# A change to a kernel

A Trainium2 kernel in raw Bass. Each change is traced through the code before it is run; then its result is given, and at the end why.

## The inputs

From the reference program:

~~~python
D_MODEL = 1024
BATCH = 1
SEQ = 1024
DEPTH = 1
CHUNK = 64
Q_BLOCK = 128
HEAD_DIM = 64
N_HEADS_FOX = 8
N_HEADS_DSA = 8
IDX_HEADS = 8
IDX_DIM = 64
TOPK_MAX = 256
ROPE_THETA = 10000.0
N_GROUPS = 4
EXPERTS_PER_GROUP = 8
N_EXPERTS = N_GROUPS * EXPERTS_PER_GROUP
TOP_K_INNER = 2
D_EXPERT = 512
EPS = 1e-6
W_FOX = N_HEADS_FOX * HEAD_DIM
W_DSA = N_HEADS_DSA * HEAD_DIM
IN_SPLITS = (W_FOX, W_FOX, W_FOX, N_HEADS_FOX,
             W_DSA, HEAD_DIM, HEAD_DIM,
             IDX_HEADS * IDX_DIM, IDX_DIM, IDX_HEADS,
             D_MODEL, D_MODEL)
IN_COLS = 3 * W_FOX + N_HEADS_FOX + W_DSA + 2 * HEAD_DIM + IDX_HEADS * IDX_DIM + IDX_DIM + IDX_HEADS + 2 * D_MODEL
N_ATTN_HEADS = 8
N_DELTA_HEADS = 8
ATTN_WIDTH = N_ATTN_HEADS * HEAD_DIM
DELTA_WIDTH = N_DELTA_HEADS * HEAD_DIM
MIX_WIDTH = ATTN_WIDTH + DELTA_WIDTH
DILATED_BRANCHES = ((128, 1), (512, 4), (2048, 16))
PAD_UNIT = 2048
N_BUCKETS = 32
MAX_DISTANCE = 2048
CONV_WIDTH = 4
NEG_INF = -1e30
def setup_inputs(seed=0):
    out = dict(first_inputs(seed))
    for name, value in second_inputs(seed + 1).items():
        if name != "x":
            out[name + "_2"] = value
    return out
def setup_inputs(seed=0):
    import zlib
    import numpy as np
    out = dict(_drawn_inputs(seed))
    spreads = {}
    factors = {'ada_b': 2.975,
     'norm1_g': 5.06,
     'norm2_g': 2.759,
     'b_gate': 8.0,
     'qn_fox': 8.0,
     'kn_fox': 8.0,
     'qn_dsa': 8.0,
     'kn_dsa': 8.0,
     'router_b_grp': 8.0,
     'router_b_exp': 8.0,
     'norm_attn_g_2': 4.325,
     'rel_bias_2': 3.257,
     'delta_norm_g_2': 8.0,
     'norm_ffn_g_2': 3.701}
    for name, (base, spread) in spreads.items():
        noise = np.random.default_rng([zlib.crc32(name.encode()), seed]).standard_normal(out[name].shape)
        drawn = base * np.exp(spread * noise) if base else spread * noise
        out[name] = __import__('jax').numpy.asarray(drawn.astype(out[name].dtype))
    for name, factor in factors.items():
        out[name] = (out[name] * factor).astype(out[name].dtype)
    return out
~~~

## The kernel

This version passes the check below. Parts that the changes do not touch are left out, as marked.

~~~python
from contextlib import ExitStack, contextmanager
import numpy as np
import concourse.bass as bass
from concourse import mybir
P = 128
S = 1024
D = 1024
NT = S // P
KD = D // P
H = 8
DH = 64
W = H * DH
CH = 512
EPS = 1e-6
NEG = -1e30
FIRST_CHUNKS = 2 * D // CH
C_FQ, C_FK, C_FV, C_FLOG = 0, W, 2 * W, 3 * W
# ... lines 18 to 22 left out
C_IW = C_IK + DH
C_GATE = C_IW + H
# ... lines 25 to 40 left out
        self.eng, self.sem, self.count, self.base = eng, sem, 0, 0
# ... lines 42 to 47 left out
        self.base = i * per_turn
    def leave(self, turns):
        assert self.count == self.entered + self.per_turn, self.count - self.entered
        self.base = 0
# ... lines 52 to 61 left out
    for sem in g.sems:
        nc.release_semaphore(sem)
    g.sems.clear()
def rows(dram):
    return dram.rearrange("(t p) n -> p t n", p=P)
def row_bcast(vec, n):
    return vec.rearrange("(a n) -> a n", a=1).broadcast_to([P, n])
def row_sums(nc, row, w, cT, c):
    for half in range(2):
# ... lines 71 to 77 left out
        last = nc.tensor.matmul(out[:, j:j + 1], row[:, j * P:(j + 1) * P], pick[:, :], start=True, stop=True)
    return last
def modulation(nc, g):
    NJ = 6 * D // P
    with stage(nc, g) as ctx:
        sb = lambda name, shape, dt=F32: ctx.enter_context(nc.sbuf_tensor(name, shape, dt))
        pb = lambda name, shape: ctx.enter_context(nc.psum_tensor(name, shape, F32))
        w = [sb(f"ada{n}", [P, KD, CH]) for n in range(FIRST_CHUNKS)]
        row = [sb(f"mod_row{b}", [P, CH]) for b in range(2)]
        vec_rows = sb("vec_rows", [6 * KD, P])
        bias_rows = [sb(f"bias_rows{b}", [NJ, P]) for b in range(2)]
        biasT, cT = g.biasT, g.cT
# ... lines 90 to 92 left out
        small = g.sem("mod_small")
# ... lines 94 to 96 left out
        summed, row_copied, turned = g.sem("mod_summed"), g.sem("mod_row_copied"), g.sem("mod_turned")
        picked = g.sem("mod_picked")
        smalls = [(g.ident[:, :], g.d["c_ident"]), (bias_rows[0][:, :], g.d["ada_b"][0].rearrange("(r p) -> r p", p=P)),
                  (bias_rows[1][:, :], g.d["b_ada_2"][0].rearrange("(r p) -> r p", p=P))]
# ... lines 101 to 138 left out
        def _(dve):
# ... lines 140 to 151 left out
    sb = lambda name, shape: ctx.enter_context(nc.sbuf_tensor(name, shape, F32))
# ... lines 153 to 155 left out
    def sem(name):
        g.sems.append(nc.alloc_semaphore(name))
        return g.sems[-1]
    g.sem = sem
# ... lines 160 to 162 left out
    g.biasT, g.cT = sb("biasT", [P, 96]), sb("cT", [P, 2 * KD])
# ... lines 164 to 166 left out
    g.chain = lambda eng: Chain(eng, g.sem(f"chain{nc.next_id()}"))
    return g
def sparse_columns(nc, g, x_dram, hT, dqT, dkT, iqT, ikT, dv, wi, scratch, space, aT):
    G = H + 1
    HF = DH // 2
    REST = 3 * DH + H
    with stage(nc, g) as ctx:
        sb = lambda n, shape, dt=F32: ctx.enter_context(nc.sbuf_tensor("sc_" + n, shape, dt))
        bank = [ctx.enter_context(nc.psum_tensor(f"sc_bank{b}", [P, CH], F32)) for b in range(8)]
# ... lines 176 to 184 left out
        sem = lambda n: g.sem("sc_" + n)
        x_loaded = [sem(f"x_loaded{b}") for b in range(2)]
        squared, scaled, x_flipped, normed, gained = (sem(n) for n in ("squared", "scaled", "x_flipped", "normed", "gained"))
        rest_loaded, dq_loaded, iq_loaded, small = sem("rest_loaded"), sem("dq_loaded"), sem("iq_loaded"), sem("small")
# ... lines 189 to 195 left out
        smalls = [(pos_i[:, :, :], g.d["positions"][0].rearrange("(t p u) -> p t u", p=P, u=1)), (inv[:, :], row_bcast(g.d["c_inv"], HF))]
# ... lines 197 to 201 left out
        def _(sp):
            def load_x(t):
                sp.dma_start(x[t % 2][:, :], rows(x_dram)[:, t, :]).then_inc(x_loaded[t % 2], 16)
# ... lines 205 to 215 left out
            w, w_vector = side_buffers(space, aT)
# ... lines 217 to 220 left out
        def _(pe):
# ... lines 222 to 228 left out
            def product(t, w, to, loaded, count, copied, done):
# ... lines 230 to 262 left out
        def _(act):
# ... lines 264 to 317 left out
        def _(dve):
# ... lines 319 to 385 left out
def side_work():
    columns = [C_FQ, C_FK, C_FV] + list(range(C_GATE, N1, CH))
    vectors = list(range(FIRST_CHUNKS * CH, 6 * D, CH))
    logs = [("log", 0, t) for t in range(NT)]
    tasks = []
# ... lines 391 to 393 left out
    tasks = logs + tasks
# ... lines 395 to 411 left out
def load_vector(nc, g, eng, w, n):
    c = side_work()[1][n]
    eng.dma_start(w, g.d["ada_w"][0].rearrange("(k p) n -> p k n", p=P)[:, :, c:c + CH]).then_inc(g.vector_loaded, 16)
def choose(nc, g, iqT, ikT, mask, hT, wi, space, aT):
    HALF = [slice(0, DH), slice(DH, P)]
    with stage(nc, g) as ctx:
        sb = lambda n, shape, dt=F32: ctx.enter_context(nc.sbuf_tensor("ch_" + n, shape, dt))
# ... lines 419 to 422 left out
        w, w_vector = side_buffers(space, aT)
        w_log = sb("w_log", [P, KD, H])
        OUTS = 4
        out = [sb(f"out{b}", [P, CH]) for b in range(OUTS)]
        side_ps = [ctx.enter_context(nc.psum_tensor(f"ch_side{b}", [P, CH], F32)) for b in range(2)]
        row = [sb(f"row{b}", [P, CH]) for b in range(2)]
# ... lines 429 to 431 left out
        rectified, used = g.sem("ch_rectified"), g.sem("ch_used")
# ... lines 433 to 448 stand in the diff
                if i in turn_behind and turn_behind[i] + 1 < len(vectors):
                    sp.wait_ge(weighed, 4 * (turn_behind[i] + 1))
                    load_vector(nc, g, sp, w_vector, turn_behind[i] + 1)
        @block.tensor
        def _(pe):
            def side(i, kind, n, t):
                if i >= 2:
                    pe.wait_ge(side_copied, i - 1)
                if kind == "log":
                    pe.wait_ge(log_loaded, 16)
                    by, width = w_log, H
                else:
                    pe.wait_ge(g.columns_loaded[n % 2], 16 * (n // 2 + 1))
                    by, width = w[n % 2], CH
# ... lines 463 to 465 left out
            def turn(k):
                pe.wait_ge(weighed, 4 * (k + 1))
                if k == 0:
                    pe.wait_ge(one_set, 1)
                row_columns(nc, mod_ps[:, 4 * k:4 * k + 4], row[k % 2], one).then_inc(turned, 1)
# ... lines 471 to 490 left out
        def _(act):
            def side(i, kind, n, t):
                act.wait_ge(side_done, i + 1)
                c, width = (C_FLOG, H) if kind == "log" else (columns[n], CH)
# ... lines 495 to 502 stand in the diff
                if u >= 2:
# ... lines 504 to 507 left out
                for kind, n, tile in shares[u]:
                    side(i, kind, n, tile)
                    i += 1
            for kind, n, tile in left:
                side(i, kind, n, tile)
                i += 1
            for b in range(OUTS):
# ... lines 515 to 533 stand in the diff
            def gather(t, p):
                u = (t - first) * (H // 2) + p
# ... lines 536 to 552 left out
            for t in range(first, NT):
                w = (t + 1) * P
                sc = score[t % 2][:, 0:w]
                dve.wait_ge(used, H * (t - first + 1))
# ... lines 557 to 563 left out
            dve.wait_ge(turned, len(vectors))
            cols = slice(FIRST_CHUNKS * CH // P, 6 * D // P)
            chain(nc.vector.tensor_tensor(g.modT[:, cols], mod_ps[:, 0:4 * len(vectors)], g.biasT[:, cols], ALU.add))
def attending(nc, g, dqT, dkT, dv, mask, space, dsa, aT):
    PAIRS = H // 2
    HALF = [slice(0, DH), slice(DH, P)]
    with stage(nc, g) as ctx:
        sb = lambda n, shape, dt=F32: ctx.enter_context(nc.sbuf_tensor("ad_" + n, shape, dt))
# ... lines 572 to 580 left out
        lf, tmp, before = (space[:, 13 * D + 3 * P + n * NT * H:13 * D + 3 * P + (n + 1) * NT * H].rearrange("p (t h) -> p t h", h=H) for n in range(3))
# ... lines 582 to 591 left out
        sem = lambda n: g.sem("ad_" + n)
        qk_loaded, v_loaded, lf_loaded, small = sem("qk_loaded"), sem("v_loaded"), sem("lf_loaded"), sem("small")
# ... lines 594 to 597 left out
        biased, logged, f_ready, cumulated, lined, ones_set = (sem(n) for n in ("biased", "logged", "f_ready", "cumulated", "lined", "ones_set"))
        scored, reduced, exped = [sem(f"scored{a}") for a in range(2)], sem("reduced"), sem("exped")
        flipped, copied = sem("flipped"), [sem(f"copied{b}") for b in range(2)]
        weighted, inverted, taken = sem("weighted"), sem("inverted"), sem("taken")
        units = [(fox, t, p) for fox in (False, True) for t in range(NT) for p in range(PAIRS)]
        U, DSA = len(units), NT * PAIRS
# ... lines 604 to 628 left out
        out_v = g.d["w_out"][0].rearrange("(k p) n -> p k n", p=P)
        smalls = [(tri[:, :], g.d["c_tri"]), (f_bias[:, :], row_bcast(g.d["b_fgt"][0], H)), (causal[:, :], g.d["c_causal"])]
# ... lines 631 to 633 left out
        def _(sp):
            def load_plain(t):
                if t >= 2:
                    sp.wait_ge(restored, PAIRS * (t - 1))
                sp.dma_start(plain[t % 2], g.d["decay_line"][:, t * P:(t + 1) * P].unsqueeze(0).broadcast_to([P, H, P])).then_inc(plain_loaded[t % 2], 16)
            sp.dma_start(lf[:, :, :], rows(g.d["proj1"])[:, :, C_FLOG:C_FLOG + H]).then_inc(lf_loaded, 16)
            for dst, src in smalls:
                sp.dma_start(dst, src).then_inc(small, 16)
            sp.dma_start(qk, rows(g.d["proj1"])[:, :, C_FQ:C_FQ + 2 * W]).then_inc(qk_loaded, 16)
            sp.dma_start(v, rows(g.d["proj1"])[:, :, C_FV:C_FV + W]).then_inc(v_loaded, 16)
            sp.wait_ge(line_stored, 16)
# ... lines 645 to 660 stand in the diff
            for t in range(NT):
# ... lines 662 to 665 left out
            for t in range(NT):
                nc.gpsimd.tensor_tensor(by_head(qk[:, t, :]), by_head(qk[:, t, :]), q_stat[:, t, :].unsqueeze(2).broadcast_to([P, 2 * H, DH]), ALU.mult).then_inc(normed, 1)
            def mask_block(t):
                pool.wait_ge(plain_loaded[t % 2], 16 * (t // 2 + 1))
                nc.gpsimd.tensor_tensor(decay[:, :, t * P:(t + 1) * P], plain[t % 2], causal[:, :].unsqueeze(1).broadcast_to([P, H, P]), ALU.add).then_inc(masked, 1)
            pool.wait_ge(small, 16 * len(smalls))
# ... lines 672 to 679 left out
        def _(pe):
# ... lines 681 to 774 left out
        def _(act):
# ... lines 776 to 822 left out
        def _(dve):
# ... lines 824 to 844 left out
            def result(T):
                fox, t, _ = units[T * PAIRS]
# ... lines 847 to 849 left out
                first = 0 if fox else PAIRS
# ... lines 851 to 856 left out
            for u in range(U):
# ... lines 858 to 869 left out
                if u == U_BIAS:
                    dve.wait_ge(lf_loaded, 16)
                    TT(lf[:, :, :], lf[:, :, :], f_bias[:, :].unsqueeze(1).broadcast_to([P, NT, H]), ALU.add).then_inc(biased, 1)
# ... lines 873 to 897 left out
                    dve.sem_inc(turned_copied[0], 1)
# ... lines 899 to 906 stand in the diff
        dkT, v, wi = sb("dkT", [P, S]), sb("v", [P, NT, DH]), sb("wi", [P, NT, H])
        dqT = dsa[:, 0:H // 2 * S].rearrange("p (h s) -> p h s", s=S)
        mask = dsa[:, H // 2 * S:H // 2 * S + mask_offset(NT)]
        with ExitStack() as inner:
            hT = space[:, 0:KD * S].rearrange("p (k s) -> p k s", s=S)
            iqT = space[:, KD * S:KD * S + H // 2 * S].rearrange("p (h s) -> p h s", s=S)
            ikT = inner.enter_context(nc.sbuf_tensor("at_ikT", [P, S], F32))
            sparse_columns(nc, g, x_dram, hT, dqT, dkT, iqT, ikT, v, wi, mask, space, aT)
            choose(nc, g, iqT, ikT, mask, hT, wi, space, aT)
        attending(nc, g, dqT, dkT, v, mask, space, dsa, aT)
NG, EG, NE, F = 4, 8, 32, 512
# ... lines 918 to 920 left out
def joining(nc, g, space, dsa, aT):
# ... lines 922 to 924 left out
    with stage(nc, g) as ctx:
        sb = lambda n, shape, dt=F32: ctx.enter_context(nc.sbuf_tensor("jn_" + n, shape, dt))
        bank = [ctx.enter_context(nc.psum_tensor(f"jn_bank{b}", [P, CH], F32)) for b in range(8)]
# ... lines 928 to 935 stand in the diff
        w = sb("w", [P, KD, R])
# ... lines 937 to 959 left out
        for t in range(NT):
            chunk_at["first", t] = len(chunk_at)
            if t % 2 == 1:
                chunk_at["second", t] = len(chunk_at)
        turns = {t: [n for (_, at), n in chunk_at.items() if at == t - 1 or (t == 2 and at == 0)] for t in range(2, NT + 2)}
        EARLY = NT - 2
        logit_bank = lambda t: bank[5] if t < EARLY else bank[2 + t - EARLY]
# ... lines 967 to 976 stand in the diff
        to_exp, from_exp = sem("to_exp"), sem("from_exp")
        onehot, counted, iota, ranked = sem("onehot"), sem("counted"), sem("iota"), sem("ranked")
        picked, owned, owners, placed, weighted, told, valued, tabled, owners_at, sorted_ = (sem(n) for n in ("picked", "owned", "owners", "placed", "weighted", "told", "valued", "tabled", "owners_at", "sorted"))
# ... lines 980 to 982 left out
        smalls = [(w[:, :, 0:NG], g.d["router_w_grp"][0].rearrange("(k p) n -> p k n", p=P)),
                  (w[:, :, NG:R], g.d["router_w_exp"][0].rearrange("(k p) n -> p k n", p=P)),
                  (bias[:, 0:NG], row_bcast(g.d["router_b_grp"][0], NG)), (bias[:, NG:R], row_bcast(g.d["router_b_exp"][0], NE)),
                  (pick[:, :], row_bcast(g.d["c_pick"], NE)), (tri[:, :], g.d["c_tri_strict"])]
        block = ctx.enter_context(nc.Block())
        @block.sync
        def _(sp):
            def load_gate(t):
# ... lines 991 to 1008 stand in the diff
                    sp.wait_ge(x_stored[t % 2], 16 * (t // 2))
                    load_x(t)
                load_mod(chunk_at["first", t] + 1)
                if t + 2 < NT:
                    sp.wait_ge(mixed, 2 * (t + 1))
                    load_gate(t + 2)
                if ("second", t) in chunk_at and t + 1 < NT:
                    load_mod(chunk_at["second", t] + 1)
            w13, w2 = expert_weights(space, aT)
# ... lines 1018 to 1023 stand in the diff
        @block.tensor
        def _(pe):
            def merge(t, c):
                pe.wait_ge(proj_loaded[c], 32)
                if t >= 1:
                    pe.wait_ge(taken, 2 * (t - 1) + c + 1)
                for s in range(2):
                    for k in range(K):
                        last = nc.tensor.matmul(bank[2 * c + s][:, :], aT[:, s * K + k, t * P:(t + 1) * P], w_proj[:, s, k, cols(c)], start=k == 0, stop=k == K - 1)
                last.then_inc(product, 1)
            def flip_m(t):
                pe.wait_ge(mixed, 2 * t + 2)
                if t == 1:
                    pe.wait_ge(m_copied, 1)
                elif t >= 2:
                    pe.wait_ge(x_copied, t - 1)
                for k in range(KD):
# ... lines 1041 to 1047 stand in the diff
                    if c == 1:
                        pe.wait_ge(l_taken, min(t, EARLY))
# ... lines 1050 to 1056 stand in the diff
                if t + 1 < NT:
                    pe.wait_ge(m_copied, t + 2)
# ... lines 1059 to 1063 left out
            def logit(t):
                if t == 0:
                    pe.wait_ge(small, 16 * len(smalls))
                pe.wait_ge(x_copied, t + 1)
                pe.wait_ge(added, 2 * t + 2)
                if t >= EARLY:
                    pe.wait_ge(taken, 2 * NT)
                for n in turns[t + 2]:
                    pe.wait_ge(weighed, KD * (n + 1))
# ... lines 1073 to 1076 left out
            def count(n, to, tiles):
                flat = lambda a: a[:, tiles, :].rearrange("p a b -> p (a b)")
                pe.wait_ge(onehot, n + 1)
                pe.wait_ge(taken, 2 * NT)
                nc.tensor.matmul(to, tri[:, :], flat(t32), start=True, stop=False)
                return nc.tensor.matmul(to, ones[:, :], flat(ahead), start=False, stop=True)
            for k in range(KD):
# ... lines 1084 to 1101 stand in the diff
            logit(NT - 2)
            flip_x(NT - 1)
# ... lines 1104 to 1115 left out
            pe.wait_ge(weighted, 1)
            for i in range(2 * NT):
                last = nc.tensor.matmul(bank[4][:, 0:TABLE], picks[0][:, i, :], in_block[1][:, i, :], start=i == 0, stop=i == 2 * NT - 1)
            last.then_inc(valued, 1)
        @block.scalar
# ... lines 1121 to 1127 stand in the diff
                if t >= 2:
                    act.wait_ge(projected, 2 * (t - 1))
                for n in range(2):
                    last = nc.scalar.copy(mT[t % 2][:, 4 * n:4 * n + 4, :], by_tile(bank[6 + n]))
# ... lines 1132 to 1158 left out
            nc.scalar.activation(t4[:, :, :], t4[:, :, :], ACT.Exp)
# ... lines 1160 to 1171 stand in the diff
            nc.gpsimd.iota(place[:, :], [[0, 1]], base=0, channel_multiplier=1, **exact).then_inc(iota, 1)
            nc.gpsimd.iota(empty[:, :], [[0, 1]], base=SLOTS + 1, channel_multiplier=1, **exact).then_inc(iota, 1)
            nc.gpsimd.iota(code[:, :, :], [[4 * P, NT], [1, 2]], base=1, channel_multiplier=4, **exact).then_inc(iota, 1)
            nc.gpsimd.memset(g.entries[:, :, :], 0).then_inc(iota, 1)
            for t in range(NT + 2):
                if t >= 2:
                    pool.wait_ge(added, 2 * (t - 2) + 2)
# ... lines 1179 to 1186 stand in the diff
            pool.wait_ge(iota, 6)
            pool.wait_ge(product, 2 * NT)
            for n, tiles in enumerate((range(EARLY), range(EARLY, NT))):
# ... lines 1190 to 1199 left out
        def _(dve):
# ... lines 1201 to 1208 left out
            V.tensor_copy(gate1[:, CH:D], bank[5][:, :]).then_inc(gate_set, 1)
            def mix(t, c):
                dve.wait_ge(product, 2 * t + c + 1)
                dve.wait_ge(opened, t + 1)
# ... lines 1213 to 1216 left out
                TT(open_[1], open_[1], bank[2 * c + 1][:, :], ALU.mult).then_inc(taken, 1)
                dve.wait_ge(taken, 2 * t + c + 1)
# ... lines 1219 to 1232 left out
            def weigh(at, t):
                if (at, t) in chunk_at:
                    n = chunk_at[at, t]
                    dve.wait_ge(mod_loaded, 16 * (n + 1))
                    if n >= ACCS:
                        dve.wait_ge(l_taken, min(t_ - 1 for t_, ns in turns.items() if n - ACCS in ns))
                    to = acc[n % ACCS][:, :]
                    TS(to, w_mod[:, 0, :], g.cT[:, KD:KD + 1], None, ALU.mult).then_inc(weighed, 1)
                    for k in range(1, KD):
                        dve.wait_ge(weighed, KD * n + k)
                        V.scalar_tensor_tensor(to, w_mod[:, k, :], g.cT[:, KD + k:KD + k + 1], to, ALU.mult, ALU.add).then_inc(weighed, 1)
# ... lines 1244 to 1284 left out
            for t in range(NT):
# ... lines 1286 to 1293 stand in the diff
                    residual(t - 1, 0)
                    weigh("second", t)
                    residual(t - 1, 1)
            early, late = slice(0, EARLY), slice(EARLY, NT)
            scale_rows(NT - 2)
            route(early)
            residual(NT - 1, 0)
            residual(NT - 1, 1)
# ... lines 1302 to 1314 left out
            chain(TT(both[:, :, :, :], o[:, :, :, :], start[:, :].unsqueeze(1).unsqueeze(1).broadcast_to([P, NT, 2, NE]), ALU.mult))
            chain(V.tensor_reduce(block_at[:, :, :], both[:, :, :, :], AX, ALU.add))
            chain(TT(block_at[:, :, :], block_at[:, :, :], turn[:, :, :], ALU.add))
            pairs = lambda a, half: a[:, half * NT // 2:(half + 1) * NT // 2, :].rearrange("p t j -> p (t j)").unsqueeze(2).broadcast_to([P, NT, TABLE])
            for half in range(2):
                TT(in_block[0][:, half * NT:(half + 1) * NT, :], blocks_iota[:, :].unsqueeze(1).broadcast_to([P, NT, TABLE]), pairs(block_at, half), ALU.is_equal).then_inc(placed, 1)
            TT(tmp[:, :], end[:, :], place[:, 0:1].broadcast_to([P, NE]), ALU.is_le).then_inc(owners_at, 1)
            dve.wait_ge(owners_at, 1)
            chain(V.tensor_reduce(owner[:, :], tmp[:, :], AX, ALU.add))
            TS(owner[:, :], owner[:, :], float(NE - 1), None, ALU.min).then_inc(owned, 1)
            dve.wait_ge(told, 1)
            dve.wait_ge(iota, 6)
            codes = bank[3][:, 0:TABLE]
            chain(TS(token_i[:, :], codes, 0.25, -0.375, ALU.mult, ALU.add))
            V.tensor_copy(g.entries[:, :, 0], token_i[:, :]).then_inc(tabled, 1)
            dve.wait_ge(owners, 1)
# ... lines 1331 to 1346 left out
            TT(in_block[1], in_block[0], weight[:, :, :].rearrange("p t j -> p (t j)").unsqueeze(2).broadcast_to([P, 2 * NT, TABLE]), ALU.mult).then_inc(weighted, 1)
# ... lines 1348 to 1354 left out
def experts(nc, g, space, dsa, aT):
    with stage(nc, g) as ctx:
        sb = lambda n, shape, dt=F32: ctx.enter_context(nc.sbuf_tensor("ex_" + n, shape, dt))
# ... lines 1358 to 1372 left out
        sem = lambda n: g.sem("ex_" + n)
# ... lines 1374 to 1386 left out
        def _(sp):
            turns = pairs_but_one(sp)
            expert_of = lambda n: sp.value_load(g.experts[0:1, n], min_val=0, max_val=NE - 1)
            def load_up(expert, b):
                for s, (wd, loaded) in enumerate(((g.d["exp_w1"], w1_loaded), (g.d["exp_w3"], w3_loaded))):
                    src = wd[0].rearrange("e (k p) f -> p e k f", p=P)[:, bass.ds(expert, 1), :, :]
                    sp.dma_start(w13[b][s].unsqueeze(1), src).then_inc(loaded[b], 16)
            def load_down(expert, b):
                src = g.d["exp_w2"][0].rearrange("e (k p) f -> p e k f", p=P)[:, bass.ds(expert, 1), :, :]
# ... lines 1396 to 1408 left out
        def _(pool):
# ... lines 1410 to 1431 left out
        def _(pe):
# ... lines 1433 to 1488 left out
        def _(act):
# ... lines 1490 to 1507 left out
        def _(dve):
# ... lines 1509 to 1527 left out
def weave(*streams):
    ahead = [[place, s] for s in streams for place in [next(s, None)] if place is not None]
    while ahead:
        first = min(ahead, key=lambda a: a[0])
# ... lines 1532 to 1538 left out
        self.sem, self.names = sem, names
# ... lines 1540 to 1553 left out
def mixer(nc, g):
    WC = 3 * W
    PAIRS = H // 2
    with stage(nc, g) as ctx:
        sb = lambda n, shape: ctx.enter_context(nc.sbuf_tensor("mx_" + n, shape, F32))
        duo = [ctx.enter_context(nc.psum_tensor(f"mx_duo{b}", [P, 2, CH], F32)) for b in range(4)]
        bank = [duo[b // 2][:, b % 2, :] for b in range(8)]
# ... lines 1561 to 1614 left out
        sem = lambda n: g.sem("mx_" + n)
# ... lines 1616 to 1621 left out
        product, copied, stored = sem("product"), sem("copied"), [sem(f"stored{b}") for b in range(4)]
        small, zeroed, padded = sem("small"), sem("zeroed"), sem("padded")
# ... lines 1624 to 1641 left out
        scored, reduced, exped, flipped = [sem(f"scored{a}") for a in range(2)], sem("reduced"), sem("exped"), sem("flipped")
        e_copied, weighted, inverted, taken, yT_stored = [sem(f"e_copied{b}") for b in range(2)], sem("weighted"), sem("inverted"), sem("taken"), sem("yT_stored")
# ... lines 1644 to 1656 left out
        for kind in ("z", "v"):
# ... lines 1658 to 1661 left out
        for kind in ("q", "k"):
# ... lines 1663 to 1675 left out
        U = len(order)
# ... lines 1677 to 1696 left out
        smalls = [(dt[:, :], row_bcast(g.d["dt_bias_2"][0], H)), (alog[:, :], row_bcast(g.d["a_log_2"][0], H)),
                  (cum[:, :], g.d["c_cum64"]), (last_sel[:, :, :], g.d["c_last"][:, 0:2, :]), (own[:, :], g.d["c_last"][:, 2, :]),
                  (gain[:, :], row_bcast(g.d["delta_norm_g_2"][0], DH))]
# ... lines 1700 to 1728 left out
            def project():
                yield -19.0
                sp.dma_start(w_ba[:, :, :], w_v[:, :, C_B:C_B + 2 * H]).then_inc(w_loaded[3], 16)
                for c in range(3):
                    yield -18.5 if c == 0 else N3_PACE * c - 1.0
                    sp.dma_start(w_qkv[c], w_v[:, :, C_QKV + c * CH:C_QKV + (c + 1) * CH]).then_inc(w_loaded[c], 16)
                yield N3_PACE * 3 - 1.0
                for dst, src in smalls:
                    sp.dma_start(dst, src).then_inc(small, 16)
# ... lines 1738 to 1843 left out
            def project():
                for n, (at, kind, t, c) in enumerate(jobs):
                    ps = bank[n % 2]
                    yield at
                    if n >= 2:
                        pe.wait_ge(copied, n - 1)
                    if kind == "ba":
                        pe.wait_ge(n_done, 2 * t + 2)
                        pe.wait_ge(w_loaded[3], 16)
                        for k in range(KD):
                            last = nc.tensor.matmul(ps[:, 0:2 * H], hT[:, k, t * P:(t + 1) * P], w_ba[:, k, :], start=k == 0, stop=k == KD - 1)
                        last.then_inc(product, 1)
                        continue
                    if kind == "qkv":
                        pe.wait_ge(w_loaded[c], 16)
                    elif kind in "zv":
                        pe.wait_ge(half_loaded[c], 16 * (1 + (kind == "v")))
                    else:
                        pe.wait_ge(half_loaded[c // 2], 16 * (3 + (kind == "k")))
                    for k in range(KD):
                        if kind == "qkv":
                            last = nc.tensor.matmul(ps[:, :], hT[:, k, t * P:(t + 1) * P], w_qkv[c][:, k, :], start=k == 0, stop=k == KD - 1)
                        elif kind in "zv":
                            last = nc.tensor.matmul(ps[:, 0:256], hT[:, k, t * P:(t + 1) * P], w_half[c][:, k, :], start=k == 0, stop=k == KD - 1)
                        else:
                            last = nc.tensor.matmul(ps[:, :], w_half[c // 2][:, k, (c % 2) * P:(c % 2 + 1) * P], hT[:, k, t * CH:(t + 1) * CH],
                                                    start=k == 0, stop=k == KD - 1)
                    last.then_inc(product, 1)
# ... lines 1872 to 2106 left out
            def project():
                chain = g.chain(act)
                for n, (at, kind, t, c) in enumerate(jobs):
                    yield at + (1.2 if kind == "ba" else 3.6 if kind in "zv" else 7.0)
                    act.wait_ge(product, n + 1)
                    ps = bank[n % 2]
                    if kind == "ba":
                        nc.scalar.copy(ab[:, t, :], ps[:, 0:2 * H]).then_inc(copied, 1)
                    elif kind in ("q", "k"):
                        to = qT if kind == "q" else kT
                        nc.scalar.mul(to[:, c, t * CH:(t + 1) * CH], ps[:, :], DH ** -0.5 if kind == "q" else 1.0).then_inc(copied, 1)
                    else:
                        i = kept.index(n)
                        if i >= 4:
                            act.wait_ge(stored[i % 4], 16 * (i // 4))
                        wide_ = CH if kind == "qkv" else 256
                        nc.scalar.copy(out[i % 4][:, 0:wide_], ps[:, 0:wide_]).then_inc(copied, 1)
# ... lines 2124 to 2488 left out
def ending(nc, g):
# ... lines 2490 to 2496 left out
    with stage(nc, g) as ctx:
        sb = lambda n, shape: ctx.enter_context(nc.sbuf_tensor("en_" + n, shape, F32))
        bank = [ctx.enter_context(nc.psum_tensor(f"en_bank{b}", [P, CH], F32)) for b in range(8)]
# ... lines 2500 to 2502 left out
        w_out = region[:, 0:KD * D].rearrange("p (k n) -> p k n", n=D)
# ... lines 2504 to 2513 left out
        gate1, gate2 = part[:, 0:2, :].rearrange("p a n -> p (a n)"), mixed_up[:, 0:D]
# ... lines 2515 to 2522 left out
        sem = lambda n: g.sem("en_" + n)
        w_loaded, y_loaded, yT_loaded, x_loaded = [sem(f"w_loaded{c}") for c in range(2)], [sem(f"y_loaded{b}") for b in range(2)], [sem(f"yT_loaded{b}") for b in range(2)], [sem(f"x_loaded{t}") for t in range(NT)]
        gate_row, gate_set, y_flipped, y_copied = sem("gate_row"), sem("gate_set"), sem("y_flipped"), sem("y_copied")
        projected, added, squared, scaled, flipped, normed = (sem(n) for n in ("projected", "added", "squared", "scaled", "flipped", "normed"))
        gained, prepared = sem("gained"), sem("prepared")
        up_loaded, mixed, made, put, joined, silued, multiplied = [sem(f"up_loaded{b}") for b in range(2)], *(sem(n) for n in ("mixed", "made", "put", "joined", "silued", "multiplied"))
        raw_loaded, a_mixed, b_mixed, stepped, lowered = [sem(f"raw_loaded{b}") for b in range(len(raw))], *(sem(n) for n in ("a_mixed", "b_mixed", "stepped", "lowered"))
        held, gathered, summed = sem("held"), sem("gathered"), sem("summed")
        gain_loaded, gate2_row, gate2_set, rooted, done, stored = sem("gain_loaded"), sem("gate2_row"), sem("gate2_set"), sem("rooted"), sem("done"), [sem(f"stored{b}") for b in range(2)]
        shift, scale = g.modT[:, 72:72 + KD], g.modT[:, 72 + KD:72 + 2 * KD]
        gains = g.gainT[:, 3 * KD:4 * KD]
        out_v = g.d["w_out_2"][0].rearrange("(k p) n -> p k n", p=P)
# ... lines 2535 to 2623 left out
            def project(t, c):
                pe.wait_ge(w_loaded[c], 16)
                if t >= 2:
                    pe.wait_ge(added, 2 * (t - 2) + c + 1)
                for k in range(KD):
                    last = nc.tensor.matmul(bank[4 + 2 * (t % 2) + c][:, :], yT[t % 2][:, k, :], w_out[:, k, c * CH:(c + 1) * CH], start=k == 0, stop=k == KD - 1)
                last.then_inc(projected, 1)
# ... lines 2631 to 2755 left out
        def _(act):
# ... lines 2757 to 2830 left out
        def _(dve):
# ... lines 2832 to 3033 left out
def program(nc, d):
    with ExitStack() as ctx:
        scratch = lambda name, shape, dt=F32: nc.dram_tensor(name, shape, dt).ap()
        d["proj1"], d["decay_line"] = scratch("proj1", (S, N1)), scratch("decay_line", (H, S))
# ... lines 3038 to 3044 left out
        g = shared(nc, ctx, d)
# ... lines 3046 to 3051 stand in the diff
        with ExitStack() as first:
            space = first.enter_context(nc.sbuf_tensor("space", [P, 16 * D], F32))
            aT = first.enter_context(nc.sbuf_tensor("aT", [P, KD, S], F32))
            dsa = first.enter_context(nc.sbuf_tensor("dsa", [P, H // 2 * S + mask_offset(NT)], F32))
            attentions(nc, g, x, space, dsa, aT)
            g.entries = first.enter_context(nc.sbuf_tensor("entries", [P, TABLE, 4], I32))
            joining(nc, g, space, dsa, aT)
            experts(nc, g, space, dsa, aT)
# ... lines 3060 to 3078 left out
~~~

## The check

Each version is built for the chip and then run in the instruction-level simulator with its race detector on. The run must end, and the outputs must be finite and agree with the reference within bounds. A version can fail by a data race, a semaphore race, a deadlock, NaN or inf, wrong values, a read of memory that it has not written, or a refusal by the build. The simulator fills memory that was never written with NaN and refuses most reads of bytes that still belong to an earlier tile. The race detector takes semaphore waits and drains, with what follows from them, as order. Queue order serves between TensorE's matmuls and transposes, except in the row-tile case below; on another engine it does not order a compute instruction's write after an earlier compute instruction's read, whatever the distance. It also counts as data races, when nothing orders them, two engines on one PSUM bank and 32-partition quadrant, reads included; two matmuls from different row tiles of one tiling mode into one bank and quadrant; and two Pool instructions in which different Q7 cores both read or both write the same 16 partitions, the cores being counted from each operand's start partition. A wait on an engine's compute instruction covers its earlier compute instructions. Most reads of SBUF or PSUM bytes last written under another tensor's name are refused, padding included.

## Change 1, to the kernel above

~~~diff
--- before.py
+++ after.py
@@ -433,16 +433,25 @@
         log_loaded, side_done, side_copied = g.sem("ch_log_loaded"), g.sem("ch_side_done"), g.sem("ch_side_copied")
         stored = [g.sem(f"ch_stored{b}") for b in range(OUTS)]
         weighed, turned, one_set = g.sem("ch_weighed"), g.sem("ch_turned"), g.sem("ch_one_set")
+        gate_bias = sb("gate_bias", [P, 2 * D])
+        bias_loaded, biased = g.sem("ch_bias_loaded"), g.sem("ch_biased")
         first = TOPK // P
         pairs = score_pairs()
         columns, vectors, tasks, shares, left = side_work()
         turn_behind = {NT + 7 * n + 6: n for n in range(len(vectors))}
+        gate_at = lambda kind, n: columns[n] - C_GATE if kind == "column" and columns[n] >= C_GATE else None
+        gates = [i for i, (kind, n, t) in enumerate(tasks) if gate_at(kind, n) is not None]
         flat = lambda t, w: t[:, :, :].rearrange("p a b -> p (a b)")[:, 0:w]
         block = ctx.enter_context(nc.Block())
         @block.sync
         def _(sp):
             sp.dma_start(w_log[:, :, :], g.d["w_in"][0].rearrange("(k p) n -> p k n", p=P)[:, :, C_FLOG:C_FLOG + H]).then_inc(log_loaded, 16)
+            sp.dma_start(gate_bias[:, :], row_bcast(g.d["b_gate"][0], 2 * D)).then_inc(bias_loaded, 16)
             for i, (kind, n, t) in enumerate(tasks):
+                if i in gates:
+                    c = columns[n]
+                    sp.wait_ge(biased, gates.index(i) + 1)
+                    sp.dma_start(rows(g.d["proj1"])[:, t, c:c + CH], out[i % OUTS][:, :]).then_inc(stored[i % OUTS], 16)
                 if kind == "column" and t == NT - 1 and n + 2 < len(columns):
                     sp.wait_ge(side_done, i + 1)
                     load_columns(nc, g, sp, w, n + 2)
@@ -495,8 +504,9 @@
                 if i >= OUTS:
                     act.wait_ge(stored[i % OUTS], 16 * (i // OUTS))
                 nc.scalar.copy(out[i % OUTS][:, 0:width], side_ps[i % 2][:, 0:width]).then_inc(side_copied, 1)
-                act.wait_ge(side_copied, i + 1)
-                act.dma_start(rows(g.d["proj1"])[:, t, c:c + width], out[i % OUTS][:, 0:width]).then_inc(stored[i % OUTS], 16)
+                if i not in gates:
+                    act.wait_ge(side_copied, i + 1)
+                    act.dma_start(rows(g.d["proj1"])[:, t, c:c + width], out[i % OUTS][:, 0:width]).then_inc(stored[i % OUTS], 16)
             i = 0
             for u, (t, p) in enumerate(pairs):
                 act.wait_ge(dots, u + 1)
@@ -515,19 +525,34 @@
                 act.wait_ge(stored[b], 16 * len(range(b, len(tasks), OUTS)))
         @block.gpsimd
         def _(pool):
+            TT = nc.gpsimd.tensor_tensor
             nc.gpsimd.memset(one[:, :], 1.0).then_inc(one_set, 1)
-            for n in range(len(vectors)):
-                pool.wait_ge(g.vector_loaded, 16 * (n + 1))
-                if n >= 2:
-                    pool.wait_ge(turned, n - 1)
-                TT = nc.gpsimd.tensor_tensor
-                TT(w_vector, w_vector, g.cT[:, 0:KD].unsqueeze(2).broadcast_to([P, KD, CH]), ALU.mult).then_inc(weighed, 1)
-                pool.wait_ge(weighed, 4 * n + 1)
-                TT(w_vector[:, 0:4, :], w_vector[:, 0:4, :], w_vector[:, 4:8, :], ALU.add).then_inc(weighed, 1)
-                pool.wait_ge(weighed, 4 * n + 2)
-                TT(w_vector[:, 0:2, :], w_vector[:, 0:2, :], w_vector[:, 2:4, :], ALU.add).then_inc(weighed, 1)
-                pool.wait_ge(weighed, 4 * n + 3)
-                TT(row[n % 2][:, :], w_vector[:, 0, :], w_vector[:, 1, :], ALU.add).then_inc(weighed, 1)
+            def weigh(n, step):
+                if step == 0:
+                    pool.wait_ge(g.vector_loaded, 16 * (n + 1))
+                    TT(w_vector, w_vector, g.cT[:, 0:KD].unsqueeze(2).broadcast_to([P, KD, CH]), ALU.mult).then_inc(weighed, 1)
+                    return
+                pool.wait_ge(weighed, 4 * n + step)
+                if step < 3:
+                    half = KD >> step
+                    TT(w_vector[:, 0:half, :], w_vector[:, 0:half, :], w_vector[:, half:2 * half, :], ALU.add).then_inc(weighed, 1)
+                else:
+                    if n >= 2:
+                        pool.wait_ge(turned, n - 1)
+                    TT(row[n % 2][:, :], w_vector[:, 0, :], w_vector[:, 1, :], ALU.add).then_inc(weighed, 1)
+            def add_bias(i):
+                _, n, _ = tasks[i]
+                c = columns[n] - C_GATE
+                if i == gates[0]:
+                    pool.wait_ge(bias_loaded, 16)
+                pool.wait_ge(side_copied, i + 1)
+                TT(out[i % OUTS][:, :], out[i % OUTS][:, :], gate_bias[:, c:c + CH], ALU.add).then_inc(biased, 1)
+            for i in range(NT, len(tasks)):
+                if i in gates:
+                    add_bias(i)
+                n, step = divmod(i - NT, 7)
+                if 1 <= step <= 4 and n < len(vectors):
+                    weigh(n, step - 1)
         @block.vector
         def _(dve):
             chain = g.chain(dve)
@@ -645,16 +670,23 @@
             load_plain(0)
             load_plain(1)
             w_proj, w_out = joining_weights(space, dsa)
+            gate = joining_gates(space)
+            gate_v = rows(g.d["proj1"])[:, :, C_GATE:C_GATE + 2 * D]
             sp.wait_ge(reduced, 2 * DSA)
             for c in range(2):
                 for s in range(2):
                     sp.dma_start(w_proj[:, s, :, c * CH:(c + 1) * CH], proj_v[s][:, :, c * CH:(c + 1) * CH]).then_inc(g.proj_loaded[c], 16)
+            sp.dma_start(gate[0], gate_v[:, 0, :]).then_inc(g.first_gates[0], 16)
             for t in range(2, NT):
                 load_plain(t)
             sp.wait_ge(restored, PAIRS * (NT - 1))
-            sp.dma_start(w_out[0], out_v[:, :, 0:CH]).then_inc(g.out_loaded[0], 16)
-            sp.wait_ge(weighted, U)
-            sp.dma_start(w_out[1], out_v[:, :, CH:D]).then_inc(g.out_loaded[1], 16)
+            sp.dma_start(w_out[0][0], out_v[:, 0:4, 0:CH]).then_inc(g.out_loaded[0], 16)
+            for a in range(2):
+                sp.wait_ge(scored[a], U)
+            sp.dma_start(gate[1], gate_v[:, 1, :]).then_inc(g.first_gates[1], 16)
+            sp.dma_start(w_out[0][1], out_v[:, 4:8, 0:CH]).then_inc(g.out_loaded[0], 16)
+            for half in range(2):
+                sp.dma_start(w_out[1][half], out_v[:, 4 * half:4 * half + 4, CH:D]).then_inc(g.out_loaded[1], 16)
         @block.gpsimd
         def _(pool):
             pool.wait_ge(qk_loaded, 16)
@@ -899,8 +931,10 @@
             result(U // PAIRS - 1)
 def joining_weights(space, dsa):
     w_proj = dsa[:, 0:2 * W // P * D].rearrange("p (s k n) -> p s k n", s=2, n=D)
-    w_out = [space[:, a * D:(a + 4) * D].rearrange("p (k n) -> p k n", n=CH) for a in (12, 0)]
+    w_out = [[space[:, a * D:(a + 2) * D].rearrange("p (k n) -> p k n", n=CH) for a in halves] for halves in ((12, 4), (0, 2))]
     return w_proj, w_out
+def joining_gates(space):
+    return [space[:, a * D:(a + 2) * D] for a in (14, 6)]
 def attentions(nc, g, x_dram, space, dsa, aT):
     with ExitStack() as ctx:
         sb = lambda name, shape: ctx.enter_context(nc.sbuf_tensor("at_" + name, shape, F32))
@@ -928,8 +962,8 @@
         by_tile = lambda b: b[:, :].rearrange("p (k n) -> p k n", n=P)
         w_proj, w_out = joining_weights(space, dsa)
         proj_loaded, out_loaded = g.proj_loaded, g.out_loaded
-        gate_bias, gate1 = sb("gate_bias", [P, 2, D]), sb("gate1", [P, D])
-        gate = [space[:, (4 + 2 * b) * D:(6 + 2 * b) * D].rearrange("p (s n) -> p s n", n=D) for b in range(2)]
+        gate1 = sb("gate1", [P, D])
+        gate = [a.rearrange("p (s n) -> p s n", n=D) for a in joining_gates(space)]
         merged, mT = [sb(f"merged{b}", [P, D]) for b in range(2)], [sb(f"mT{b}", [P, KD, P]) for b in range(2)]
         x, xn, hT = [sb(f"x{b}", [P, D]) for b in range(2)], [sb(f"xn{b}", [P, D]) for b in range(2)], [sb(f"hT{b}", [P, KD, P]) for b in range(2)]
         stat, gain = sb("stat", [P, 2 * NT]), sb("gain", [P, KD])
@@ -967,10 +1001,10 @@
         sem = lambda n: g.sem("jn_" + n)
         mod_loaded, weighed = sem("mod_loaded"), sem("weighed")
         gate_loaded, x_loaded = ([sem(f"{n}_loaded{b}") for b in range(2)] for n in ("gate", "x"))
-        bias_loaded, small = sem("bias_loaded"), sem("small")
+        small = sem("small")
         gate_row, gate_set, gained = sem("gate_row"), sem("gate_set"), sem("gained")
         m_flipped, m_copied, x_flipped, x_copied = (sem(n) for n in ("m_flipped", "m_copied", "x_flipped", "x_copied"))
-        product, taken, biased, opened, mixed = (sem(n) for n in ("product", "taken", "biased", "opened", "mixed"))
+        product, taken, opened, mixed = (sem(n) for n in ("product", "taken", "opened", "mixed"))
         projected, added, squared, scaled = (sem(n) for n in ("projected", "added", "squared", "scaled"))
         x_stored, xn_stored = ([g.swdge_sem(f"jn_{n}_stored{b}") for b in range(2)] for n in ("x", "xn"))
         logits, l_taken = sem("logits"), sem("l_taken")
@@ -991,18 +1025,15 @@
                 sp.dma_start(gate[t % 2][:, :, :].rearrange("p a b -> p (a b)"), rows(g.d["proj1"])[:, t, C_GATE:C_GATE + 2 * D]).then_inc(gate_loaded[t % 2], 16)
             def load_x(t):
                 sp.dma_start(x[t % 2][:, :], rows(g.d["x"][0])[:, t, :]).then_inc(x_loaded[t % 2], 16)
-            sp.dma_start(gate_bias[:, :, :].rearrange("p a b -> p (a b)"), row_bcast(g.d["b_gate"][0], 2 * D)).then_inc(bias_loaded, 16)
-            load_gate(0)
-            load_gate(1)
-            load_x(0)
-            load_x(1)
-            for dst, src in smalls:
-                sp.dma_start(dst, src).then_inc(small, 16)
             def load_mod(n):
                 if n >= 1:
                     sp.wait_ge(weighed, KD * n)
                 sp.dma_start(w_mod, g.d["w_ada_2"][0].rearrange("(k p) n -> p k n", p=P)[:, :, n * CH:(n + 1) * CH]).then_inc(mod_loaded, 16)
             load_mod(0)
+            load_x(0)
+            load_x(1)
+            for dst, src in smalls:
+                sp.dma_start(dst, src).then_inc(small, 16)
             for t in range(NT):
                 if t >= 2:
                     sp.wait_ge(scaled, t - 1)
@@ -1018,6 +1049,7 @@
             sp.wait_ge(product, 2 * NT)
             sp.dma_start(w2[0], g.d["exp_w2"][0, 0].rearrange("(k p) f -> p k f", p=P)).then_inc(g.w2_loaded[0], 16)
             sp.wait_ge(mixed, 2 * NT)
+            sp.wait_ge(projected, 2 * NT - 1)
             sp.dma_start(w13[0][0], g.d["exp_w1"][0, 0].rearrange("(k p) f -> p k f", p=P)).then_inc(g.w1_loaded[0], 16)
             sp.wait_ge(weighed, KD * CHUNKS)
             sp.dma_start(w13[0][1], g.d["exp_w3"][0, 0].rearrange("(k p) f -> p k f", p=P)).then_inc(g.w3_loaded[0], 16)
@@ -1041,7 +1073,7 @@
                     last = nc.tensor.transpose(by_tile(bank[6 + k // 4])[:, k % 4, :], merged[t % 2][:, k * P:(k + 1) * P], g.ident[:, :])
                 last.then_inc(m_flipped, 1)
             def project(t, c):
-                pe.wait_ge(out_loaded[c], 16)
+                pe.wait_ge(out_loaded[c], 32)
                 pe.wait_ge(m_copied, t + 1)
                 if t >= 1:
                     pe.wait_ge(added, 2 * (t - 1) + c + 1)
@@ -1050,7 +1082,7 @@
                 else:
                     pe.wait_ge(gate_set, 1)
                 for k in range(KD):
-                    last = nc.tensor.matmul(bank[4 + c][:, :], mT[t % 2][:, k, :], w_out[c][:, k, :], start=k == 0, stop=k == KD - 1)
+                    last = nc.tensor.matmul(bank[4 + c][:, :], mT[t % 2][:, k, :], w_out[c][k // 4][:, k % 4, :], start=k == 0, stop=k == KD - 1)
                 last.then_inc(projected, 1)
             def flip_x(t):
                 pe.wait_ge(scaled, t + 1)
@@ -1084,18 +1116,20 @@
                 column = g.modT[:, 2 * KD + k:2 * KD + k + 1].broadcast_to([P, P])
                 last = nc.tensor.matmul(by_tile(bank[4 + k // 4])[:, k % 4, :], column, g.ident[:, :], start=True, stop=True)
             last.then_inc(gate_row, 1)
-            for t in range(NT):
-                merge(t, 0)
+            merge(0, 0)
+            merge(0, 1)
+            merge(1, 0)
+            flip_m(0)
+            for t in range(1, NT):
                 if t >= 2:
+                    merge(t, 0)
                     flip_x(t - 2)
                 merge(t, 1)
                 if t >= 2:
                     logit(t - 2)
-                if t >= 1:
-                    project(t - 1, 0)
+                project(t - 1, 0)
                 flip_m(t)
-                if t >= 1:
-                    project(t - 1, 1)
+                project(t - 1, 1)
             project(NT - 1, 0)
             flip_x(NT - 2)
             project(NT - 1, 1)
@@ -1121,7 +1155,9 @@
         def _(act):
             chain = g.chain(act)
             def open_gate(t):
-                act.wait_ge(biased, t + 1)
+                act.wait_ge(g.first_gates[t % 2], 16)
+                if t >= 2:
+                    act.wait_ge(gate_loaded[t % 2], 16 * (t // 2))
                 nc.scalar.activation(gate[t % 2][:, :, :], gate[t % 2][:, :, :], ACT.Sigmoid).then_inc(opened, 1)
             def copy_m(t):
                 act.wait_ge(m_flipped, t + 1)
@@ -1160,12 +1196,6 @@
             nc.scalar.activation(weight[:, :, 1], weight[:, :, 1], ACT.Exp).then_inc(from_exp, 1)
         @block.gpsimd
         def _(pool):
-            def bias_gate(t):
-                pool.wait_ge(gate_loaded[t % 2], 16 * (t // 2 + 1))
-                nc.gpsimd.tensor_tensor(gate[t % 2][:, :, :], gate[t % 2][:, :, :], gate_bias[:, :, :], ALU.add).then_inc(biased, 1)
-            chain = g.chain(pool)
-            pool.wait_ge(bias_loaded, 16)
-            bias_gate(0)
             exact = dict(allow_small_or_imprecise_dtypes=True)
             nc.gpsimd.iota(rows_iota[:, :], [[1, P]], base=0, channel_multiplier=0, **exact).then_inc(iota, 1)
             nc.gpsimd.iota(blocks_iota[:, :], [[1, TABLE]], base=0, channel_multiplier=0, **exact).then_inc(iota, 1)
@@ -1179,8 +1209,6 @@
                     pool.dma_start(rows(g.d["x1"])[:, t - 2, :], x[t % 2][:, :]).then_inc(x_stored[t % 2], 16)
                     pool.wait_ge(scaled, t - 1)
                     pool.dma_start(rows(g.d["xn2"])[:, t - 2, :], xn[t % 2][:, :]).then_inc(xn_stored[t % 2], 16)
-                if t + 1 < NT:
-                    bias_gate(t + 1)
             for b in range(2):
                 pool.wait_ge(x_stored[b], 16 * (NT // 2))
                 pool.wait_ge(xn_stored[b], 16 * (NT // 2))
@@ -1286,8 +1314,11 @@
                 if t >= 2:
                     scale_rows(t - 2)
                 mix(t, 0)
-                weigh("first", t)
+                if t >= 1:
+                    weigh("first", t)
                 mix(t, 1)
+                if t == 0:
+                    weigh("first", t)
                 if t >= 2:
                     take(t - 2)
                 if t >= 1:
@@ -3046,6 +3077,7 @@
         x = d["x"][0]
         modulation(nc, g)
         g.proj_loaded, g.out_loaded = ([nc.alloc_semaphore(f"{n}_loaded{c}") for c in range(2)] for n in ("proj", "out"))
+        g.first_gates = [nc.alloc_semaphore(f"first_gate_loaded{b}") for b in range(2)]
         g.columns_loaded, g.vector_loaded = [nc.alloc_semaphore(f"columns_loaded{b}") for b in range(2)], nc.alloc_semaphore("vector_loaded")
         g.w1_loaded, g.w3_loaded, g.w2_loaded, g.gathered = ([nc.alloc_semaphore(f"{n}{b}") for b in range(2)]
                                                              for n in ("w1_loaded", "w3_loaded", "w2_loaded", "rows_gathered"))
~~~

### Trace

1. Hunks in order.
- choose setup: adds `gate_bias` [P, 2048], `bias_loaded`, `biased`, `gates`. SP loads the bias and stores `out[i % 4]` for gate tasks.
- choose ACT: omits its store for gate tasks.
- choose Pool: the weigh steps are spread over the task index; `add_bias` works in place on `out`.
- attending SP: loads `gate[0]`, `gate[1]` on `first_gates`; `w_out` is loaded in four halves.
- `joining_weights`: `w_out[0]` at space 12–14D and 4–6D, `w_out[1]` at 0–2D and 2–4D. The gates sit at 14–16D and 6–8D.
- joining: `gate_bias`, `bias_loaded`, `biased` are dropped; SP loads are reordered; `sp.wait_ge(projected, 2 * NT - 1)` is added.
- joining PE: `out_loaded` waits for 32; `merge(1, 0)` moves ahead of `flip_m(0)`.
- joining ACT: `open_gate` waits on the loads. Pool: `bias_gate` is removed. DVE: `weigh("first", 0)` moves after `mix(0, 1)`.
- program: allocates `first_gates`.

2. Task indices in choose. `columns` has 3 + 2048/512 = 7 entries and `vectors` has (6144 − 2048)/512 = 8. There are 8 logs. With 7·8 = 56 column tasks the total is 64, and `turn_behind` = 14, 21, …, 63 fits this. If columns run in order, gates are i = 32..63. The lines that build `tasks` are left out.

3. Can SP, Pool, PE and ACT wait in a cycle? Pool runs vector n's steps at i = 9+7n..12+7n; the last, n = 7, ends at 61 ≤ 63, so `weighed` reaches 32. SP loads vector n+1 at i = 14+7n after `weighed` ≥ 4(n+1). Pool needs it at i = 16+7n. For n = 3: SP at i = 35 has waited for `biased` ≥ 4 (task 35), Pool gave `weighed` 16 at i = 33, then biases 34 and 35. Each Pool wait for the bias at index i needs ACT's copy i, which needs `stored` of i−4, from SP where i−4 is a gate task. SP's `side_done` wait at i = 39 needs only PE task 39. Step 3 at i = 12+7n waits `turned` ≥ n−1, turn n−2, placed at about i = 7n. PE's turn k at about 14+7k needs Pool through 12+7k, hence copy 12+7k, issued earlier. Every dependency points to a lower index or, at the same index, runs in the order PE, ACT, Pool, SP, so no cycle forms.

4. The `out` slot. ACT writes it; Pool waits `side_copied` ≥ i+1 and adds; SP waits `biased` ≥ rank+1 and reads. ACT rewrites at i after `stored[i % 4]` ≥ 16·(i // 4). For i = 36: `stored[0]` ≥ 144 = nine stores (0, 4, …, 32). Could increments from two queues mix on `stored`? Store 32 comes from SP after copy 32, which waited for store 28 to complete. One DMA per semaphore is in flight. `gate_bias` is read after `bias_loaded` ≥ 16 at `gates[0]`; later Pool reads follow that wait. The slice c runs 0..1536, +512 ≤ 2048. All operands are SBUF from partition 0.

5. Neighbours on Pool. `add_bias(i)` and `add_bias(i+1)` can be consecutive and both read `gate_bias[:, c:c + CH]`, with only `side_copied` waited between. The check counts different Q7 cores on the same 16 partitions. Every operand starts at partition 0, so core k touches partitions 16k..16k+15 in both, as the Trainium skill's "GPSIMD Engine Reference" gives the mapping. `w_vector` steps chain on `weighed` 4n+step. Step 0 of n+1 follows `vector_loaded`, whose load waited for `weighed` 4(n+1). `row[n % 2]` is overwritten after `turned` ≥ n−1, now placed right before that write.

6. `proj1` gate columns. ACT's final waits `stored[b]` ≥ 16·16 cover SP's stores too, so attending's `gate_v` reads come after a stage end. The bias is added once, before the store, and no longer in joining; the values are unchanged.

7. `gate[0]` into space 14–16D after `reduced` ≥ 2·DSA = 64. Before, `w_out[0]` was loaded into 12–16D only after `restored` ≥ 28. Who uses 14–16D in attending? `lf, tmp, before` span 13D+384 to 13D+576, below 14D. The offsets of `plain`, `qk`, `v`, `decay` are left out. Sizes: `qk` 8D, `v` 4D, two `plain` 2D, which with `lf` at 13D+384 fits a layout leaving 14–16D free of printed users. No printed attending line names 14–16D.

8. Loads after `scored[a]` ≥ U = 64: 6–8D, 4–6D, 0–4D. Before, 0–4D waited `weighted` ≥ U, the last read of whatever the weighting matmuls consume. Is `v` in 0–8D? If 0–8D holds the scoring operands (8D matches q and k), both `scored` waits cover their last PE reads; if `v` lay there, this would be a race. The placing lines and the increments of `scored[a]` are left out. `reduced` ≥ 2·DSA suggests two reductions per unit, one per half a, consistent with each `scored[a]` reaching U.

9. `out_loaded[0]` gets two DMAs of 16, `out_loaded[1]` two. The only printed wait is 32, the full sum, which the Trainium skill's "DMA: Bandwidth & Descriptors" treats as the sign that all data landed. `w_out[c][k // 4][:, k % 4, :]`: half 0 holds `out_v` k 0..3, half 1 k 4..7, each [P, 4, 512] = 2D. Indices agree.

10. Joining gates. `open_gate(0)`, `(1)` wait `first_gates` 16. `load_gate(2)` is the first increment of `gate_loaded[0]`; t = 2 waits 16·1, t = 7 waits 16·3 after loads 3, 5, 7. `load_gate(t + 2)` waits `mixed` ≥ 2(t+1), after ACT's sigmoid and DVE's reads. The four `w_out` halves and two gates are disjoint. `w_mod`'s place is left out; it was disjoint from the old 0–8D and 12–16D, which contain the new ranges.

11. `w13[0][0]`. The new wait `projected` ≥ 15: order is project(0,0) = 1, …, project(7,0) = 15, the last read of `w_out[0][1]` at 4–6D. `mixed` ≥ 16 covers `gate[1]` at 6–8D. A target of 4–8D is thus covered on both halves. `expert_weights` is left out; `w13[0][1]` issues behind the same waits.

12. PE order. `merge(1, 0)` waits `taken` ≥ 1 and writes banks 0, 1, read by `mix(0, 0)`, which needs `product` 1 and `opened` 1 only. `flip_m(0)` waits `mixed` 2, reachable. `product` order stays (0,0), (0,1), (1,0), (1,1), (2,0). In `project(0, c)` the waits on `m_copied` 1 and `gate_set` are unchanged. `flip_m(1)` waits `m_copied` 1 for banks 6, 7. t ≥ 2 repeats the old sequence.

13. DVE. `weigh("first", 0)` after `mix(0, 1)` remains the first chunk, so `weighed` counts keep their order. SP's `load_mod(1)` waits `weighed` 8 before `load_gate(2)`; DVE reaches that without gate 2. On Pool, the removed waits `bias_loaded` and `gate_loaded` guarded only the gate add; the iotas and stores keep their own waits. The removed `chain` has no printed use left.

14. Space. choose grows by 8 KiB per partition; the total cannot be formed from the printed lines. joining shrinks by 8 KiB.

15. Weighing. No printed line shows a race, a cycle or a wrong index. The open risks are the early writes into attending's `space` (steps 7, 8), then the 8 KiB in choose. The riskiest new access is the load into 0–8D, closed by `sp.wait_ge(scored[a], U)` for both a; the joining overlap is closed by `sp.wait_ge(projected, 2 * NT - 1)`. The forecast is a pass.

Verdict before the run: it passes the check (chance of passing: 66 in 100).

### Result

The version failed with a data race.

~~~text
RaceCondition: Single-core race (core 0)
READ(jn_blocks_iota) without proper synchronization with prior op WRITE(jn_blocks_iota) which is Pool instruction #124, but this READ is only synchronized with Pool instructions through #122.
Prior Instruction I-8503 :  PL Iota out=[dt.float32@jn_blocks_iota_set:[[51, 128], [1, 51]]] pattern=[[1, 51]] base=0 channel_multiplier=0  update:S[jn_iota]++1
Current Instruction I-9181 : DVE TensorTensor wait:S[chain8589]>=87 out=[dt.float32@dsa_set+6144:[[8704, 128], [1, 408]]] in=[dt.float32@jn_blocks_iota_set:[[51, 128], [0, 8], [1, 51]], dt.float32@jn_block_at_set:[[16, 128], [1, 8], [0, 51]]] op=AluOpType.is_equal  update:S[jn_placed]++1
~~~

## Trying a fix

The DVE `TT` that fills `in_block[0]` and increments `placed` reads `blocks_iota`, written by Pool instruction #124, but is ordered only after Pool #122. Its printed wait is on a DVE chain. Before the change, Pool ran `bias_gate(1)` to `bias_gate(7)` behind the six iota-counted instructions; `biased` released `open_gate` on ACT, and `mix` waited for `opened`, which ordered DVE after them. Removing `bias_gate` cut that path: `opened` now follows loads only. Step 13 checked Pool's own waits, not its readers. The next comparison, `TT(tmp[:, :], end[:, :], place[:, 0:1]...`, has the same gap, since `dve.wait_ge(iota, 6)` stands after both. A repair must supply that wait before the first of them; there it also covers whatever waits for `placed`.

~~~diff
--- before.py
+++ after.py
@@ -1348,4 +1348,5 @@
             chain(TT(block_at[:, :, :], block_at[:, :, :], turn[:, :, :], ALU.add))
             pairs = lambda a, half: a[:, half * NT // 2:(half + 1) * NT // 2, :].rearrange("p t j -> p (t j)").unsqueeze(2).broadcast_to([P, NT, TABLE])
+            dve.wait_ge(iota, 6)
             for half in range(2):
                 TT(in_block[0][:, half * NT:(half + 1) * NT, :], blocks_iota[:, :].unsqueeze(1).broadcast_to([P, NT, TABLE]), pairs(block_at, half), ALU.is_equal).then_inc(placed, 1)
~~~

The five iotas and the memset give exactly six increments and wait for nothing from DVE, so the new wait adds no cycle and covers both `blocks_iota` and `place`. The later equal wait stays harmless. The remaining risk is another reader in left-out lines, on PE or ACT, that also leaned on `biased`, or a fault in `experts` or later that this race hid. The run had already passed `choose`, `attending` and most of `joining`, so a pass is likelier. Chance of passing: 77 in 100.

The patched version passed the check.

The pass confirms that `dve.wait_ge(iota, 6)` before the `in_block[0]` loop orders both reads; the patched version was not run on a chip. The patch cures the fault and keeps the whole change. DVE now also waits there for iotas and a memset that these two comparisons do not read, and the later `dve.wait_ge(iota, 6)` has become redundant. The wait ahead of `place` was not tested alone.

## Why change 1 failed

The deciding rule is the check's: the detector takes semaphore waits and drains, with what follows from them, as order. Before the change, `mix(1, 0)` already followed `bias_gate(1)`, and through it all six increments of `iota`.

The Trainium skill's "Trainium Architecture — The Big Picture" says that engines synchronize only through semaphores. Whether a chip run would read stale bytes is not settled.

The trace in hindsight. Step 13 closed too early: "On Pool, the removed waits `bias_loaded` and `gate_loaded` guarded only the gate add; the iotas and stores keep their own waits." It listed the waits inside the removed block but not its increment, `then_inc(biased, 1)`, nor what that increment ordered for engines downstream. It did not check that each iota's reader waits on `iota` before reading.

Step 10 saw `open_gate` wait on the loads without noting that the Pool → ACT → DVE path through `opened` was gone. Step 15's "No printed line shows a race" is therefore false. The risks that it ranked, the early loads into `space` and the 8 KiB in `choose`, are untouched by the patch, and the patched version passes the check. The counts of `out_loaded` in step 9 and of `gate_loaded` in step 10 hold.

To carry over. When a change removes an engine's instruction together with its semaphore increment, list that engine's earlier reads and writes in the stage. For each one, check that every conflicting access on another engine is still ordered after it, by a wait of its own or by a chain of waits that does not run through the removed increment.
